# A change to a kernel

A Trainium2 kernel in raw Bass. Each change is traced through the code before it is run; then its result is given, and at the end why.

## The inputs

From the reference program:

~~~python
D_MODEL = 2048
BATCH = 1
SEQ = 256
DEPTH = 1
CHUNK = 64
HEAD_DIM = 64
SWA_HEADS = (D_MODEL // 2) // HEAD_DIM
SWA_KV_HEADS = 2
SWA_GROUP = SWA_HEADS // SWA_KV_HEADS
WINDOW = 128
WINDOW_CHUNKS = WINDOW // CHUNK
BAND = WINDOW_CHUNKS * CHUNK
SB_HEADS = (D_MODEL // 2) // HEAD_DIM
SB_BLOCK = 128
NUM_BUCKETS = 32
MAX_DISTANCE = 128
W_QA = SWA_HEADS * HEAD_DIM
W_KVA = SWA_KV_HEADS * HEAD_DIM
W_SB = SB_HEADS * HEAD_DIM
MIX_WIDTH = W_QA + W_SB
IN_WIDTH = W_QA + 2 * W_KVA + 3 * W_SB
SPLITS = (W_QA, W_QA + W_KVA, W_QA + 2 * W_KVA, W_QA + 2 * W_KVA + W_SB, W_QA + 2 * W_KVA + 2 * W_SB)
D_FF = -(-8 * D_MODEL // (3 * 256)) * 256
N_MOD = 6
EPS = 1e-6
kernel_name = "hybrid_swa_sink_stickbreak_adaln_block"
_drawn_inputs = setup_inputs
def setup_inputs(seed: int = 0) -> dict:
    key = jax.random.key(seed)
    ks = jax.random.split(key, 20)
    f32 = jnp.float32
    nrm = lambda k, shape, s: jax.random.normal(k, shape, f32) * s
    return {
        "x": nrm(ks[0], (BATCH, SEQ, D_MODEL), 1.0),
        "c": nrm(ks[1], (BATCH, D_MODEL), 1.0),
        "w_ada": nrm(ks[2], (DEPTH, D_MODEL, N_MOD * D_MODEL), 0.5 * D_MODEL ** -0.5),
        "b_ada": nrm(ks[3], (DEPTH, N_MOD * D_MODEL), 0.01),
        "g_mix": 1.0 + nrm(ks[4], (DEPTH, D_MODEL), 0.02),
        "w_in": nrm(ks[5], (DEPTH, D_MODEL, IN_WIDTH), D_MODEL ** -0.5),
        "b_in": nrm(ks[6], (DEPTH, IN_WIDTH), 0.02),
        "rel_bias": nrm(ks[7], (NUM_BUCKETS, SWA_HEADS), 0.5),
        "sinks": nrm(ks[8], (DEPTH, SWA_HEADS), 1.0),
        "g_out_a": 1.0 + nrm(ks[9], (DEPTH, W_QA), 0.02),
        "g_out_b": 1.0 + nrm(ks[10], (DEPTH, W_SB), 0.02),
        "w_o": nrm(ks[11], (DEPTH, MIX_WIDTH, D_MODEL), MIX_WIDTH ** -0.5),
        "b_o": nrm(ks[12], (DEPTH, D_MODEL), 0.02),
        "g_ffn": 1.0 + nrm(ks[13], (DEPTH, D_MODEL), 0.02),
        "w_gate": nrm(ks[14], (DEPTH, D_MODEL, D_FF), D_MODEL ** -0.5),
        "w_up": nrm(ks[15], (DEPTH, D_MODEL, D_FF), D_MODEL ** -0.5),
        "w_down": nrm(ks[16], (DEPTH, D_FF, D_MODEL), D_FF ** -0.5),
        "g_final": 1.0 + nrm(ks[17], (D_MODEL,), 0.02),
    }
def setup_inputs(seed=0):
    import zlib
    import numpy as np
    out = dict(_drawn_inputs(seed))
    spreads = {}
    factors = {'b_ada': 3.798,
     'g_mix': 8.0,
     'b_in': 3.714,
     'sinks': 8.0,
     'g_out_a': 8.0,
     'g_out_b': 8.0,
     'b_o': 8.0,
     'g_ffn': 8.0,
     'g_final': 2.838}
    for name, (base, spread) in spreads.items():
        noise = np.random.default_rng([zlib.crc32(name.encode()), seed]).standard_normal(out[name].shape)
        drawn = base * np.exp(spread * noise) if base else spread * noise
        out[name] = __import__('jax').numpy.asarray(drawn.astype(out[name].dtype))
    for name, factor in factors.items():
        out[name] = (out[name] * factor).astype(out[name].dtype)
    return out
~~~

## The kernel

This version passes the check below. Parts that the changes do not touch are left out, as marked.

~~~python
from contextlib import ExitStack
import math
import numpy as np
import concourse.bass as bass
from concourse import mybir
F32 = mybir.dt.float32
F32R = mybir.dt.float32r
BF16 = mybir.dt.bfloat16
ALU = mybir.AluOpType
ACT = mybir.ActivationFunctionType
P = 128
D = 2048
TOK = 256
NBLK = TOK // P
KC = D // P
FF = 5632
FC = FF // P
HEADS = 16
DH = 64
EPS = 1e-6
VECS = 89
SCALE = DH ** -0.5
NEG = -1e30
BUCKETS, MAX_DISTANCE, CHUNK = 32, 128, 64
REL = 2 * P + P - 1
QA, KA, VA, QS, KS, VS = 0, 1024, 1152, 1280, 2304, 3328
N = 512
HALF = 1024
GROUPS_IN = [("kvA", KA, "kv", 4), ("qA0", QA, "T", 8), ("qA1", QA + N, "T", 8),
             ("kS0", KS, "T", 8), ("qS0", QS, "T", 8), ("vS0", VS, "N", 8),
             ("kS1", KS + N, "T", 8), ("qS1", QS + N, "T", 8), ("vS1", VS + N, "N", 8)]
IN_SLOTS = sum(g[3] for g in GROUPS_IN)
OUT_SLOTS = 2 * 4 * 4
MAIN = IN_SLOTS + OUT_SLOTS
EARLY = 10
SUM2_AFTER = 5
ORDER = ([(0, 0), (0, 1)] + [(g, s) for g in (1, 2) for s in range(4)] + [(0, 2), (0, 3)]
         + [(g, s) for g in (1, 2) for s in range(4, 8)]
         + [(g, s) for g in range(3, len(GROUPS_IN)) for s in range(GROUPS_IN[g][3])]
         + [(len(GROUPS_IN) + n, s) for n in range(OUT_SLOTS // 4) for s in range(4)])
END = [max(t for t in range(MAIN) if ORDER[t][0] == g) + 1 for g in range(len(GROUPS_IN) + OUT_SLOTS // 4)]
RING = 4
AHEAD = 3
F_ITERS = FF // N
F_SLOTS = 16
DOWN_BASE = MAIN + F_ITERS * F_SLOTS
DOWN_SLOTS = FC // 2
ADA_RING1 = 8
ADA_RING = 2
PIECE = (0, 2, 1, 3) + tuple(range(4, 12))
ADA_ITERS = 8
Z = 3
START = [17 + 2 * n for n in range(24)] + [65, 67, 69, 71, 72, 74, 76, 77]
STEP2, STEP3 = 3, 5
def heads_at(slot, lag):
    return [n for n in range(2 * HEADS) if START[n] + lag == slot]
def group_at(slot):
    g, s = ORDER[slot]
    return g, s, GROUPS_IN[g][3] if g < len(GROUPS_IN) else 4
def ended_in(slot, kinds):
    return [g for g, group in enumerate(GROUPS_IN) if END[g] == slot + 1 and group[2] in kinds]
def ada_tiles(slot):
    double = (10, 12, 14, 16, 20, 24, 27, 30, 36, 40, 44, 50)
    n = slot - EARLY + sum(d < slot for d in double)
    return [k for k in range(n, n + 1 + (slot in double)) if k < 6 * KC]
T_JOBS = ([(22, "gate1", 0), (23, "gate1", 1), (37, "gate1", 2), (38, "gate1", 3), (53, "col", 6)]
          + [(56 + j, "oA", j) for j in range(4)]
          + [(70, "oB", 0), (72, "col", 7), (74, "oB", 1), (77, "oB", 2), (83, "oB", 3), (85, "col", 8), (96, "col", 9)])
T0 = 5
def t_jobs_after(slot):
    return [(i, kind, j) for i, (at, kind, j) in enumerate(T_JOBS) if at == slot]
def fills_until(kind, index):
    return T0 + next(i for i, job in enumerate(T_JOBS) if job[1:] == (kind, index)) + 1
OA_DONE_SLOT = 53
OB_DONE_SLOT = 83
MEAN_LAG, INV_LAG, REFINE_LAG = 2, 3, 4
BO_LOAD_SLOT = 62
BO_AT = {64: 0, 66: 1, 68: 2, 70: 3}
SCALE2_SLOT = 98
X2_AT = {91: [0, 1], 95: [2, 3], 99: [4, 5]}
def build(nc, x, c, w_ada, b_ada, g_mix, w_in, b_in, rel_bias, sinks, g_out_a, g_out_b, w_o, b_o,
          g_ffn, w_gate, w_up, w_down, g_final, ident_c, flip_c, tri_c, causal_c, band_c, onehot_c, out):
    x_d = x.rearrange("b (t p) d -> p (b t) d", p=P)
    out_d = out.rearrange("b (t p) d -> p (b t) d", p=P)
    w_ada, w_in, w_o, w_gate, w_up, w_down = (
        w.rearrange("l (k p) n -> p (l k) n", p=P) for w in (w_ada, w_in, w_o, w_gate, w_up, w_down))
    def over_partitions(row_ap):
        return row_ap.partition_broadcast(P)
    with ExitStack() as ctx:
        def sb(name, shape, dt=F32, stack=ctx):
            return stack.enter_context(nc.sbuf_tensor(name, shape, dt))
        def sem(name):
            return ctx.enter_context(nc.semaphore(name))
# ... lines 94 to 110 left out
        stage = sb("stage", [P, 2, N])
        ident = sb("ident", [P, P])
        ones = sb("ones", [P, P])
        cols = sb("cols", [P, P])
        mods = sb("mods", [P, 6, KC])
        c_act = sb("c_act", [P, KC])
        scale1 = sb("scale1", [P, KC])
        scale2 = sb("scale2", [P, KC])
# ... lines 119 to 121 left out
        with ExitStack() as a:
            with ExitStack() as s:
                ada1 = sb("ada1", [P, ADA_RING1, HALF], F32, s)
                flip = sb("flip", [P, P], F32, s)
                band = sb("band", [P, 2 * P], F32, s)
# ... lines 127 to 159 left out
            sink = sb("sink", [P, HEADS], F32, a)
            rowmax = sb("rowmax", [P, HEADS, NBLK], F32, a)
            negmax = sb("negmax", [P, HEADS, NBLK], F32, a)
            den = sb("den", [P, HEADS, NBLK], F32, a)
            sink_part = sb("sink_part", [P, HEADS, NBLK], F32, a)
            diag = gated[:, 0:NBLK * P].rearrange("p (b n) -> p b n", b=NBLK)
            causal = gated[:, 2 * P:3 * P]
            vecs = gated[:, 3 * P:4 * P]
            junk = bias[:, 12:16, :].rearrange("p h j -> p (h j)")
        hid_hi = sb("hid_hi", [P, FC, TOK], F32R)
        hid_lo = sb("hid_lo", [P, FC, TOK], F32R)
        table_d = nc.dram_tensor("table_d", [HEADS, REL + 1], F32, kind="Internal")
        gemm = ctx.enter_context(nc.psum_tensor("gemm", [P, 4, N], F32))
        zb = ctx.enter_context(nc.psum_tensor("zb", [P, Z, N], F32))
        tb = ctx.enter_context(nc.psum_tensor("tb", [P, N], F32))
        vecs_in = sem("vecs_in")
        const_in = sem("const_in")
        x_in = sem("x_in")
        vb_in = sem("vb_in")
        raw_in = [sem(f"raw_in{i}") for i in range(RING)]
        ada1_in = [sem(f"ada1_in{i}") for i in range(ADA_RING1)]
        ada_in = [sem(f"ada_in{i}") for i in range(ADA_RING)]
        hi_made = sem("hi_made")
        lo_made = sem("lo_made")
        slot_used = sem("slot_used")
        act_evicted = sem("act_evicted")
        dve_evicted = sem("dve_evicted")
        acc_clear = sem("acc_clear")
        acc_seed = sem("acc_seed")
        ada_used = sem("ada_used")
        tb_full = sem("tb_full")
        tb_empty = sem("tb_empty")
        zb_full = sem("zb_full")
        zb_empty = sem("zb_empty")
        fills_made = sem("fills_made")
        cast_made = sem("cast_made")
        cols_made = sem("cols_made")
        c_made = sem("c_made")
        ssq_made = sem("ssq_made")
        mean_made = sem("mean_made")
# ... lines 200 to 239 left out
        N_IN = len(GROUPS_IN)
        V_IN = [g for g, s in enumerate(GROUPS_IN) if s[2] == "N"]
        A_IN = [g for g, s in enumerate(GROUPS_IN) if s[2] == "T"]
        PAIRS_X, PAIRS_O = KC // 2, 4
        PART_A, PART_B, PART_2 = PAIRS_X, PAIRS_X + PAIRS_O, PAIRS_X + 2 * PAIRS_O
        ACT_MAIN = len(A_IN) + 1
        DVE_MAIN = len(V_IN) + 1 + 8
        def wait_banks(eng, g):
            if g == 0:
                eng.wait_ge(zb_empty, PAIRS_X + HEADS // 2)
            if g < 3:
                return
            o = g - 2
            if o < N_IN and GROUPS_IN[o][2] != "N":
                eng.wait_ge(act_evicted, sum(1 for k in range(o + 1) if GROUPS_IN[k][2] != "N"))
            if o >= N_IN or GROUPS_IN[o][2] != "T":
                eng.wait_ge(dve_evicted, sum(1 for k in range(o + 1) if k >= N_IN or GROUPS_IN[k][2] != "T"))
        def banks(g):
            return 2 * (g % 2)
        block = ctx.enter_context(nc.Block())
        @block.sync
        def _(sp):
            def load_first(k):
                q, kc = divmod(k, KC)
                sp.dma_start(ada1[:, k % ADA_RING1, :], w_ada[:, kc, PIECE[q] * HALF:(PIECE[q] + 1) * HALF]
                             ).then_inc(ada1_in[k % ADA_RING1], 16)
            for k in range(ADA_RING1):
                load_first(k)
            for dst, src in ((tri[:], tri_c), (causal, causal_c), (flip[:], flip_c), (band[:], band_c),
                             (onehot[:], onehot_c), (rel_sb[:], rel_bias)):
                sp.dma_start(dst, src).then_inc(const_in, 16)
            for b in range(NBLK):
                sp.dma_start(resid[:, b, :], x_d[:, b, :]).then_inc(x_in, 16)
            def load_raw(t):
                g, s, _ = group_at(t)
                if t >= RING:
                    sp.wait_ge(lo_made, t - RING + 1)
                r = t % RING
                if g == 0:
                    src = w_in[:, 4 * s:4 * s + 4, KA:KA + 2 * P]
                    dst = raw[:, r, :].rearrange("p (k n) -> p k n", k=4)
                elif g < N_IN:
                    col = GROUPS_IN[g][1]
                    src = w_in[:, 2 * s:2 * s + 2, col:col + N]
                    dst = raw[:, r, :].rearrange("p (k n) -> p k n", k=2)
                else:
                    half, n = divmod(g - N_IN, 4)
                    src = w_o[:, 8 * half + 2 * s:8 * half + 2 * s + 2, n * N:(n + 1) * N]
                    dst = raw[:, r, :].rearrange("p (k n) -> p k n", k=2)
                sp.dma_start(dst, src).then_inc(raw_in[r], 16)
            def load_ada(k):
                q, kc = 4 + k // KC, k % KC
                if k >= ADA_RING:
                    sp.wait_ge(ada_used, 64 + k - ADA_RING + 1)
                sp.dma_start(ada[:, k % ADA_RING, :], w_ada[:, kc, q * HALF:(q + 1) * HALF]
                             ).then_inc(ada_in[k % ADA_RING], 16)
            between = {24: range(RING), 41: [4], 42: [5], 43: [6], 46: [7], 49: [8], 51: [9], 53: [10], 55: [11], 57: [12]}
            for k in range(ADA_RING1, 4 * KC):
                sp.wait_ge(ada_used, k - ADA_RING1 + 1)
                load_first(k)
                for t in between.get(k, []):
                    load_raw(t)
            sp.dma_start(bvS[:], over_partitions(b_in[0, VS:VS + 1024])).then_inc(vb_in, 16)
            sp.dma_start(bvA[:], over_partitions(b_in[0, VA:VA + P])).then_inc(vb_in, 16)
            sp.dma_start(sink[:], over_partitions(sinks[0, :])).then_inc(vb_in, 16)
            for t in range(EARLY + AHEAD, EARLY + RING + AHEAD):
                load_raw(t)
                if t < EARLY + AHEAD + ADA_RING:
                    load_ada(t - EARLY - AHEAD)
            for t in range(EARLY, MAIN):
# ... lines 310 to 314 left out
                if t == BO_LOAD_SLOT:
                    sp.wait_ge(tb_full, fills_until("oA", 3))
                    sp.wait_ge(ssq_made, 4)
                    sp.dma_start(bo[:], over_partitions(b_o[0, :])).then_inc(bo_in, 16)
            def gate_up(first, end, half):
                with sp.Fori(0, end - first) as i:
                    for k in range(F_SLOTS):
                        w, s = (w_gate, k) if k < 8 else (w_up, k - 8)
                        sp.wait_ge(lo_made, i * F_SLOTS + (MAIN + first * F_SLOTS + k - RING + 1))
                        sp.dma_start(raw[:, k % RING, :].rearrange("p (k n) -> p k n", k=2),
                                     w[:, 2 * s:2 * s + 2, bass.ds(i * N + first * N, N)]
                                     ).then_inc(raw_in[k % RING], 16)
                        if half is not None and k % 4 == 0:
                            j = k // 4
                            sp.wait_ge(ada_used, i * 4 + (160 + KC * half + j - ADA_RING + 1))
                            sp.dma_start(ada[:, j % ADA_RING, :],
                                         w_ada[:, bass.ds(i * 4 + j, 1), (10 + half) * HALF:(11 + half) * HALF]
                                         .rearrange("p k n -> p (k n)")).then_inc(ada_in[j % ADA_RING], 16)
            gate_up(0, 4, 0)
            gate_up(4, 8, 1)
            gate_up(8, F_ITERS, None)
            with sp.Fori(0, 2) as i:
                for s in range(2 * DOWN_SLOTS):
                    g, ss = divmod(s, DOWN_SLOTS)
                    sp.wait_ge(lo_made, i * (2 * DOWN_SLOTS) + (DOWN_BASE + s - RING + 1))
                    sp.dma_start(raw[:, s % RING, :].rearrange("p (k n) -> p k n", k=2),
                                 w_down[:, 2 * ss:2 * ss + 2, bass.ds(i * (2 * N) + g * N, N)]
                                 ).then_inc(raw_in[s % RING], 16)
            sp.wait_ge(fin_made, 2)
            sp.dma_start(out_d[:, 0, 0:3 * N], fin[:, 0, 0:3 * N]).then_inc(stored, 16)
            sp.wait_ge(fin1_made, 1)
            sp.dma_start(out_d[:, 1, :], fin[:, 1, :]).then_inc(stored, 16)
            sp.wait_ge(fin_made, 3)
            sp.dma_start(out_d[:, 0, 3 * N:4 * N], fin[:, 0, 3 * N:4 * N]).then_inc(stored, 16)
            sp.wait_ge(stored, 16 * 3)
        @block.gpsimd
        def _(pool):
            nc.gpsimd.memset(ones[:], 1.0).then_inc(fills_made, 1)
            nc.gpsimd.memset(negones[:], -1.0).then_inc(fills_made, 1)
            for q in range(12):
                if 2 <= q < 6:
                    pool.wait_ge(tb_full, q)
                elif q >= 6:
                    pool.wait_ge(tb_full, fills_until(*{4: ("gate1", 1), 5: ("gate1", 3)}.get(q - 2, ("col", q - 2))))
                nc.gpsimd.memset(acc[:, q % 2, :], 0.0).then_inc(acc_clear, 1)
                pool.wait_ge(acc_clear, q + 1)
                pool.dma_start(acc[0:1, q % 2, :], b_ada[:, PIECE[q] * HALF:(PIECE[q] + 1) * HALF]).then_inc(acc_seed, 16)
                pool.wait_ge(acc_seed, 16 * (q + 1))
            pool.wait_ge(slot_used, DOWN_BASE)
            pool.dma_start(gfin[:], over_partitions(g_final)).then_inc(gfin_in, 16)
        @block.tensor
        def _(pe):
            mm, tr = nc.tensor.matmul, nc.tensor.transpose
            pe.wait_ge(vecs_in, 16 * 10)
            tr(tb[:, 0:VECS], vecs[0:VECS, :], ident[0:VECS, 0:VECS]).then_inc(tb_full, 1)
            pe.wait_ge(const_in, 16 * 6)
            mm(zb[0:HEADS, 0, 0:REL + 1], rel_sb[:], onehot[:], start=True, stop=True).then_inc(zb_full, 1)
            for j in range(PAIRS_X):
                if j == 0:
                    pe.wait_ge(diag_made, 2)
                    pe.wait_ge(x_in, 32)
                if j >= 2:
                    pe.wait_ge(zb_empty, j - 1)
                for cc in range(2):
                    for b in range(NBLK):
                        last = mm(zb[:, (1 + j) % Z, cc * TOK + b * P:cc * TOK + (b + 1) * P],
                                  resid[:, b, (2 * j + cc) * P:(2 * j + cc + 1) * P], diag[:, b, :],
                                  start=True, stop=True, skip_group_check=True)
                last.then_inc(zb_full, 1)
            pe.wait_ge(rows_in, 16)
            pe.wait_ge(cast_made, 3)
            for j in range(HEADS // 2):
                pe.wait_ge(zb_empty, PAIRS_X + j - 1)
                bank = (1 + PAIRS_X + j) % Z
                mm(zb[:, bank, :], flip[:], table_rows[:, 2 * j:2 * j + 2, :], start=True, stop=False)
                mm(zb[:, bank, :], ident_bf[:], band_bf[:].unsqueeze(1).broadcast_to([P, 2, 2 * P]),
                   start=False, stop=True).then_inc(zb_full, 1)
            def sum_cols(q):
                for n in range(8):
                    last = mm(tb[:, n:n + 1], acc[:, q % 2, n * P:(n + 1) * P], ones[:, 0:1],
                              start=True, stop=True, skip_group_check=True)
                return last
            pe.wait_ge(fills_made, 2)
            def first_sum(q):
                pe.wait_ge(ada_used, (q + 1) * KC)
                pe.wait_ge(tb_empty, q + 1)
                sum_cols(q).then_inc(tb_full, 1)
            for q in range(2):
                first_sum(q)
            def tokens_out(g, r, kcs, first, last_kc, hi, lo, width=N, base=0, wbase=0, wstep=N):
                for j, kc in enumerate(kcs):
                    for b in range(NBLK):
                        o = gemm[:, banks(g) + b, 0:width] if width == N else zb[:, 2, b * width:(b + 1) * width]
                        a_hi, a_lo = hi[:, kc, b * P:(b + 1) * P], lo[:, kc, b * P:(b + 1) * P]
                        h = w_hi[:, r, wbase + j * wstep:wbase + j * wstep + width]
                        l = w_lo[:, r, wbase + j * wstep:wbase + j * wstep + width]
                        st = first and j == 0 and (width == N or b == 0)
                        mm(o, a_hi, h, start=st, stop=False, skip_group_check=True)
                        mm(o, a_lo, h, start=False, stop=False, skip_group_check=True)
                        end = mm(o, a_hi, l, start=False, stop=(last_kc and j == len(kcs) - 1), skip_group_check=True)
                return end
            def columns_out(g, r, kcs, first, last_kc, hi, lo, ntiles=4, wstep=N):
                for j, kc in enumerate(kcs):
                    for n in range(ntiles):
                        o = (zb[:, 1, 0:TOK] if ntiles == 1 else
                             gemm[:, banks(g) + n // 2, (n % 2) * TOK:(n % 2 + 1) * TOK])
                        h = w_hi[:, r, j * wstep + n * P:j * wstep + (n + 1) * P]
                        l = w_lo[:, r, j * wstep + n * P:j * wstep + (n + 1) * P]
                        st = first and j == 0 and n % 2 == 0
                        mm(o, h, hi[:, kc, :], start=st, stop=False, skip_group_check=True)
                        mm(o, h, lo[:, kc, :], start=False, stop=False, skip_group_check=True)
                        end = mm(o, l, hi[:, kc, :], start=False, stop=(last_kc and j == len(kcs) - 1), skip_group_check=True)
                return end
# ... lines 428 to 511 left out
            def t_job(i, kind, j):
                pe.wait_ge(tb_empty, T0 + i)
                if kind == "gate1":
                    q = 4 + j // 2
# ... lines 516 to 520 left out
                else:
# ... lines 522 to 526 left out
                    for cc in range(2):
                        for b in range(NBLK):
                            last = tr(tb[:, cc * TOK + b * P:cc * TOK + (b + 1) * P],
                                      o[:, b, (2 * j + cc) * P:(2 * j + cc + 1) * P], ident[:])
                last.then_inc(tb_full, 1)
            def x2_transposed(j):
                pe.wait_ge(dve_evicted, DVE_MAIN - 3 + j // 2)
                if j < Z:
                    pe.wait_ge(kept, 2 * HEADS)
                else:
                    pe.wait_ge(zb_empty, PAIRS_X + 8 + j - Z + 1)
                for cc in range(2):
                    for b in range(NBLK):
                        last = tr(zb[:, j % Z, cc * TOK + b * P:cc * TOK + (b + 1) * P],
                                  resid[:, b, (2 * j + cc) * P:(2 * j + cc + 1) * P], ident[:])
                last.then_inc(zb_full, 1)
            for t in range(EARLY):
# ... lines 544 to 576 left out
            pe.wait_ge(ada_used, 12 * KC)
            pe.wait_ge(tb_empty, T0 + len(T_JOBS))
            for j in range(4):
                mm(zb[:, j, :] if j < Z else tb[:], ones[:], acc[:, j // 2, (j % 2) * N:(j % 2 + 1) * N],
                   start=True, stop=True).then_inc(gate2_made, 1)
            pe.wait_ge(stage_free, F_ITERS + 1)
            with pe.Fori(0, 2) as i:
                for s in range(2 * DOWN_SLOTS):
                    g, ss = divmod(s, DOWN_SLOTS)
                    if ss == 0:
                        pe.wait_ge(down_free, i * 4 + (2 * g + 2))
                    pe.wait_ge(lo_made, i * (2 * DOWN_SLOTS) + (DOWN_BASE + s + 1))
                    tokens_out(g, s % RING, range(2 * ss, 2 * ss + 2), ss == 0, ss == DOWN_SLOTS - 1, hid_hi, hid_lo
                               ).then_inc(slot_used, 1)
        @block.scalar
        def _(act):
            A = nc.scalar.activation
            act.dma_start(ident[:], ident_c).then_inc(vecs_in, 16)
            rows = lambda v: v.rearrange("l (r p) -> (l r) p", p=P)
            row = 0
            for src in (rows(c), rows(g_mix), rows(g_ffn), rows(g_out_a), rows(g_out_b),
                        rows(b_in[:, QS:QS + 1024]), rows(b_in[:, KS:KS + 1024]), rows(b_in[:, QA:QA + 1024]),
                        rows(b_in[:, KA:KA + P])):
                act.dma_start(vecs[row:row + src.shape[0], :], src).then_inc(vecs_in, 16)
                row += src.shape[0]
            act.sem_inc(gate_free, 1)
            act.wait_ge(tb_full, 1)
            A(cols[:, 0:VECS], tb[:, 0:VECS], ACT.Copy).then_inc(cols_made, 1)
            act.wait_ge(cols_made, 1)
            act.sem_inc(tb_empty, 1)
            A(c_act[:], cols[:, 0:16], ACT.Silu).then_inc(c_made, 1)
            nc.scalar.preload_act_table_set("natural_log_exp_and_others")
            A(qbias[:, 0:8], cols[:, 64:72], ACT.Copy, scale=SCALE).then_inc(c_made, 1)
            A(qbias[:, 8:16], cols[:, 80:88], ACT.Copy, scale=SCALE).then_inc(c_made, 1)
            act.wait_ge(zb_full, 1)
            A(yT[0:HEADS, 0:2, :].rearrange("p a b -> p (a b)")[:, 0:REL + 1], zb[0:HEADS, 0, 0:REL + 1],
              ACT.Copy).then_inc(table_kept, 1)
            act.wait_ge(table_kept, 1)
            act.dma_start(table_d.ap(), yT[0:HEADS, 0:2, :].rearrange("p a b -> p (a b)")[:, 0:REL + 1]).then_inc(table_out, 16)
            act.wait_ge(table_out, 16)
            act.dma_start(table_rows[:], bass.AP(table_d, 0, [[1, P], [REL + 1, HEADS], [1, 2 * P]])).then_inc(rows_in, 16)
            def first_inv_rms(n):
                v, y = stat[:, 6 * n:6 * n + 2], stat[:, 6 * n + 2:6 * n + 4]
                act.wait_ge(mean_made, n + 1)
                A(y, v, ACT.Ln).then_inc(lns_made, 1)
                act.wait_ge(lns_made, n + 1)
                A(y, y, ACT.Exp, scale=-0.5).then_inc(inv_made, 1)
            act.wait_ge(x_in, 32)
            for b in range(NBLK):
                A(yT[:, 8 * b:8 * b + 8, :].rearrange("p a b -> p (a b)"), resid[:, b, :], ACT.Square,
                  accum_out=ssq[:, 0, b, 0:1]).then_inc(ssq_made, 1)
            first_inv_rms(0)
            for j in range(PAIRS_X):
                act.wait_ge(zb_full, 2 + j)
                A(yT[:, 2 * j:2 * j + 2, :], zb[:, (1 + j) % Z, :].rearrange("p (a b) -> p a b", a=2),
                  ACT.Copy).then_inc(zb_empty, 1)
            for j in range(HEADS // 2):
                act.wait_ge(zb_full, 2 + PAIRS_X + j)
                A(bias[:, 2 * j:2 * j + 2, :], zb[:, (1 + PAIRS_X + j) % Z, :].rearrange("p (a b) -> p a b", a=2),
                  ACT.Copy).then_inc(zb_empty, 1)
            def first_take(q):
                act.wait_ge(tb_full, 2 + q)
                piece, half = divmod(PIECE[q], 2)
                A(mods[:, piece, half * 8:(half + 1) * 8], tb[:, 0:8], ACT.Copy).then_inc(tb_empty, 1)
            for q in range(2):
                first_take(q)
            def split_pair(j, pair, src, scale, shift, hi, release=None):
                if j >= 2:
                    act.wait_ge(part_lo, j - 1)
                for cc in range(2):
                    k = 2 * pair + cc
                    A(stage[:, j % 2, cc * TOK:(cc + 1) * TOK], src(cc), ACT.Identity, scale=scale[:, k:k + 1],
                      bias=0.0 if shift is None else shift[:, k:k + 1]).then_inc(part_full, 1)
                act.wait_ge(part_full, 2 * j + 2)
                if release is not None:
                    act.sem_inc(release, 1)
                A(hi[:, 2 * pair:2 * pair + 2, :], stage[:, j % 2, :].rearrange("p (a b) -> p a b", a=2),
                  ACT.Copy).then_inc(part_hi, 1)
            def high(r, loaded, used):
                act.wait_ge(raw_in[r], loaded)
                if used is not None:
                    act.wait_ge(slot_used, used)
                A(w_hi[:, r, :], raw[:, r, :], ACT.Copy).then_inc(hi_made, 1)
            def high_main(t):
                high(t % RING, 16 * (t // RING + 1), t - RING + 1 if t >= RING else None)
# ... lines 662 to 664 left out
            for j in range(PAIRS_X // 2):
                split_pair(j, j, lambda cc: yT[:, 2 * j + cc, :], scale1, mods[:, 0, :], act_hi)
            for t in range(RING, EARLY + AHEAD):
                high_main(t)
# ... lines 669 to 672 left out
            for j in range(PAIRS_X // 2, PAIRS_X):
                split_pair(j, j, lambda cc: yT[:, 2 * j + cc, :], scale1, mods[:, 0, :], act_hi)
            def evict(g):
                kind = GROUPS_IN[g][2]
                name = GROUPS_IN[g][0]
                act.wait_ge(slot_used, END[g])
                if kind == "kv":
                    A(kA[0:DH, 0, :], zb[0:DH, 1, 0:TOK], ACT.Identity, bias=cols[0:DH, 88:89])
                    A(kA[DH:P, 1, :], zb[DH:P, 1, 0:TOK], ACT.Identity, bias=cols[DH:P, 88:89]).then_inc(act_evicted, 1)
                    act.wait_ge(act_evicted, 1)
                    act.dma_start(kA[DH:P, 0, :], kA[0:DH, 0, :]).then_inc(kA_in, 16)
# ... lines 684 to 687 left out
                for n in range(4):
                    src = gemm[:, banks(g) + n // 2, (n % 2) * TOK:(n % 2 + 1) * TOK]
                    col = 4 * int(name[-1]) + n
                    if name[0] == "q":
                        b = qbias[:, (8 if name[1] == "A" else 0) + col:(8 if name[1] == "A" else 0) + col + 1]
                        last = A(dst[:, first + n, :], src, ACT.Identity, bias=b, scale=SCALE)
                    else:
                        last = A(dst[:, first + n, :], src, ACT.Identity, bias=cols[:, 72 + col:73 + col])
                last.then_inc(act_evicted, 1)
            def softmax_exp(n):
                act.wait_ge(shifted, n + 1)
                pr = prob[:, n % Z, :]
                A(pr[:, 0:P], pr[:, 0:P], ACT.Exp, bias=negmax[:, n, 0:1], accum_out=den[:, n, 0:1])
                A(pr[:, P:3 * P], pr[:, P:3 * P], ACT.Exp, bias=negmax[:, n, 1:2],
                  accum_out=den[:, n, 1:2]).then_inc(exped, 1)
            def softplus(n):
                pr = prob[:, n % Z, :]
                act.wait_ge(scored, n + 1)
                A(pr, zb[:, n % Z, 0:3 * P], ACT.Abs).then_inc(absed, 1)
                act.wait_ge(absed, n - HEADS + 1)
                A(pr, pr, ACT.Exp, scale=-1.0).then_inc(exped, 1)
                act.wait_ge(exped, n + 1)
                A(pr, pr, ACT.Ln, bias=1.0).then_inc(logged, 1)
            def keep(n):
                act.wait_ge(valued, n + 1)
                o, h = (oA, n) if n < HEADS else (oB, n - HEADS)
                A(o[:, :, h, :], zb[:, n % Z, 3 * P:4 * P].rearrange("p (b d) -> p b d", b=NBLK), ACT.Copy).then_inc(kept, 1)
            def weights_out(n):
                act.wait_ge(second, n + 1)
                A(probT[:, n % Z, :], zb[:, n % Z, 0:3 * P], ACT.Copy if n < HEADS else ACT.Exp).then_inc(probs, 1)
            def t_take(i, kind, j):
                act.wait_ge(tb_full, T0 + i + 1)
                if kind == "gate1":
                    A(gate1[:, j * N:(j + 1) * N], tb[:], ACT.Copy).then_inc(tb_empty, 1)
                elif kind == "col":
                    A(mods[:, j // 2, (j % 2) * 8:(j % 2 + 1) * 8], tb[:, 0:8], ACT.Copy).then_inc(tb_empty, 1)
                else:
                    base, g0, hi = (PART_A, 48, oTa_hi) if kind == "oA" else (PART_B, 56, oTb_hi)
                    if kind == "oB" and j == 0:
                        act.wait_ge(slot_used, IN_SLOTS)
                    split_pair(base + j, j, lambda cc: tb[:, cc * TOK:(cc + 1) * TOK], cols[:, g0:g0 + 8], None, hi, tb_empty)
            sums = 2
            def squares(row, b, src, col=0, out=junk):
                nonlocal sums
                act.wait_ge(ssq_made, sums)
                sums += 1
                A(out[:, 0:src.shape[1]], src, ACT.Square,
                  accum_out=ssq[:, row, b, col:col + 1]).then_inc(ssq_made, 1)
            def x2_take(j):
                act.wait_ge(zb_full, 2 + PAIRS_X + HEADS // 2 + j)
                A(yT[:, 2 * j:2 * j + 2, :], zb[:, j % Z, :].rearrange("p (a b) -> p a b", a=2), ACT.Copy).then_inc(zb_empty, 1)
            def x2_squares(n):
                act.wait_ge(dve_evicted, DVE_MAIN - 3 + n)
                for b in range(NBLK):
                    squares(3, b, resid[:, b, n * N:(n + 1) * N], n, probT[:].rearrange("p z j -> p (z j)"))
# ... lines 743 to 782 left out
            with act.Fori(0, F_ITERS) as i:
                for k in range(F_SLOTS):
                    t = MAIN + k + AHEAD
                    high(t % RING, i * (4 * F_SLOTS) + 16 * (t // RING + 1), i * F_SLOTS + (t - RING + 1))
                    if k == 7:
                        act.wait_ge(slot_used, i * F_SLOTS + (MAIN + 8))
                        act.wait_ge(stage_free, i + 1)
                        A(stage[:], gemm[:, 0:2, :], ACT.Silu).then_inc(gate_free, 1)
                act.wait_ge(up_free, i + 2)
                A(hid_hi[:, bass.ds(i * 4, 4), :], stage[:].rearrange("p a (b t) -> p (a b) t", b=2),
                  ACT.Copy).then_inc(hid_high, 1)
            for j in range(4):
                act.wait_ge(gate2_made, 4)
                last = A(acc[:, j // 2, (j % 2) * N:(j % 2 + 1) * N], zb[:, j, :] if j < Z else tb[:], ACT.Copy)
            last.then_inc(gate2_kept, 1)
            with act.Fori(0, (4 * DOWN_SLOTS - AHEAD - 1) // RING) as i:
                for k in range(RING):
                    t = DOWN_BASE + k + AHEAD
                    high(t % RING, i * 16 + 16 * (t // RING + 1), i * RING + (t - RING + 1))
            nc.scalar.preload_act_table_set("natural_log_exp_and_others")
            t = DOWN_BASE + 4 * DOWN_SLOTS - 1
            high(t % RING, 16 * (t // RING + 1), t - RING + 1)
# ... lines 805 to 811 left out
            act.wait_ge(norm_made, 1)
            A(fin[:, 1, 0:3 * N], fin[:, 1, 0:3 * N], ACT.Copy, scale=stat[:, 25:26]).then_inc(fin1_made, 1)
        @block.vector
        def _(dve):
            V = nc.vector
            links = 0
            norms = 0
            def link(ins):
                nonlocal links
                links += 1
                ins.then_inc(chained, 1)
                dve.wait_ge(chained, links)
            def mean_square(s, sums, width):
                V.tensor_scalar(stat[:, s:s + 2], sums, 1.0 / width, EPS, ALU.mult, ALU.add).then_inc(mean_made, 1)
            def refine(s):
                nonlocal norms
                norms += 1
                v, y, t = (stat[:, s + 2 * j:s + 2 * j + 2] for j in range(3))
                dve.wait_ge(inv_made, norms)
                link(V.scalar_tensor_tensor(t, y, -0.5, y, ALU.mult, ALU.mult))
                link(V.tensor_tensor(t, t, v, ALU.mult))
                link(V.scalar_tensor_tensor(v, t, 1.5, y, ALU.add, ALU.mult))
            def inv_rms(s, sums, width):
                mean_square(s, sums, width)
                refine(s)
            dve.sem_inc(up_free, 1)
            dve.sem_inc(stage_free, 1)
            dve.sem_inc(down_free, 4)
            dve.wait_ge(c_made, 1)
            def add_tile(q, kc, w, first_wait, before):
                if kc == 0:
                    dve.wait_ge(acc_seed, first_wait)
                else:
                    dve.wait_ge(ada_used, before)
                V.scalar_tensor_tensor(acc[:, q % 2, :], w, c_act[:, kc:kc + 1], acc[:, q % 2, :],
                                       ALU.mult, ALU.add).then_inc(ada_used, 1)
            for k in range(KC):
                dve.wait_ge(ada1_in[k % ADA_RING1], 16 * (k // ADA_RING1 + 1))
                add_tile(0, k, ada1[:, k % ADA_RING1, :], 16, k)
            dve.wait_ge(const_in, 16 * 6)
            V.tensor_copy(ident_bf[:], ident[:]).then_inc(cast_made, 1)
            V.tensor_copy(causal_bf[:], causal).then_inc(cast_made, 1)
            V.tensor_copy(band_bf[:], band[:]).then_inc(cast_made, 1)
            dve.wait_ge(ssq_made, 2)
            inv_rms(0, ssq[:, 0, :, 0], D)
            for b in range(NBLK):
                V.tensor_scalar(diag[:, b, :], ident[:], stat[:, b:b + 1], None, ALU.mult).then_inc(diag_made, 1)
            def low(r, made, used):
                dve.wait_ge(hi_made, made)
                if used is not None:
                    dve.wait_ge(slot_used, used)
                V.tensor_tensor(w_lo[:, r, :], raw[:, r, :], w_hi[:, r, :].bitcast(F32), ALU.subtract).then_inc(lo_made, 1)
            def low_pair(j, pair, hi, lo):
                dve.wait_ge(part_hi, j + 1)
                V.tensor_tensor(lo[:, 2 * pair:2 * pair + 2, :], stage[:, j % 2, :].rearrange("p (a b) -> p a b", a=2),
                                hi[:, 2 * pair:2 * pair + 2, :].bitcast(F32), ALU.subtract).then_inc(part_lo, 1)
            def low_main(t):
                low(t % RING, t + 1, t - RING + 1 if t >= RING else None)
            def scale_first(h):
                dve.wait_ge(tb_empty, 3 + 2 * h)
                V.scalar_tensor_tensor(scale1[:, 8 * h:8 * h + 8], mods[:, 1, 8 * h:8 * h + 8], 1.0,
                                       cols[:, 16 + 8 * h:24 + 8 * h], ALU.add, ALU.mult).then_inc(scale_made, 1)
            dve.wait_ge(acc_seed, 16 * 2)
            with dve.Fori(0, KC // ADA_RING1) as i:
                for k in range(ADA_RING1):
                    dve.wait_ge(ada1_in[k], i * 16 + 16 * (KC // ADA_RING1 + 1))
                    dve.wait_ge(ada_used, i * ADA_RING1 + (KC + k))
                    V.scalar_tensor_tensor(acc[:, 1, :], ada1[:, k, :], c_act[:, bass.ds(i * ADA_RING1 + k, 1)],
                                           acc[:, 1, :], ALU.mult, ALU.add).then_inc(ada_used, 1)
            for t in range(AHEAD):
                low_main(t)
            low_at = {5: 3, 9: 4, 11: 5, 13: 6, 15: 7, 17: 8, 19: 9, 22: 10, 24: 11, 26: 12}
            for k in range(2 * KC):
                dve.wait_ge(ada1_in[k % ADA_RING1], 16 * ((2 * KC + k) // ADA_RING1 + 1))
                q = 2 + k // KC
                add_tile(q, k % KC, ada1[:, k % ADA_RING1, :], 16 * (q + 1), 2 * KC + k)
                if k == 0:
                    scale_first(0)
# ... lines 890 to 897 left out
            def evict(g):
                dve.wait_ge(slot_used, END[g])
                for b in range(NBLK):
                    if g == 0:
                        last = V.tensor_tensor(vA[:, b, :], zb[:, 2, b * P:(b + 1) * P], bvA[:], ALU.add)
                    else:
                        dst, col = (vS0, 0) if g == 5 else (vS1, N)
                        last = V.tensor_tensor(dst[:, b, :], gemm[:, banks(g) + b, :], bvS[:, col:col + N], ALU.add)
                last.then_inc(dve_evicted, 1)
            def add_output(g):
                n = (g - N_IN) % 4
                dve.wait_ge(slot_used, END[g])
                s = 6 if g < N_IN + 4 else 12
                for b in range(NBLK):
                    link(V.scalar_tensor_tensor(gated[:], gemm[:, banks(g) + b, :], stat[:, s + b:s + b + 1],
                                                gate1[:, n * N:(n + 1) * N], ALU.mult, ALU.mult))
                    rs = resid[:, b, n * N:(n + 1) * N]
                    link(V.tensor_tensor(rs, rs, gated[:], ALU.add))
                dve.sem_inc(dve_evicted, 1)
            def shift(n):
                dve.wait_ge(scored, n + 1)
                z, pr = zb[:, n % Z, :], prob[:, n % Z, :]
                V.tensor_tensor_reduce(pr[:, 0:P], z[:, 0:P], bias[:, n, P:2 * P], 1.0, sink[:, n:n + 1],
                                       ALU.add, ALU.max, rowmax[:, n, 0:1])
                V.tensor_tensor_reduce(pr[:, P:3 * P], z[:, P:3 * P], bias[:, n, :], 1.0, sink[:, n:n + 1],
                                       ALU.add, ALU.max, rowmax[:, n, 1:2]).then_inc(maxed, 1)
                dve.wait_ge(maxed, n + 1)
                V.tensor_scalar(negmax[:, n, :], rowmax[:, n, :], -1.0, None, ALU.mult).then_inc(shifted, 1)
            def softplus_end(n):
                dve.wait_ge(logged, n - HEADS + 1)
                pr = prob[:, n % Z, :]
                V.scalar_tensor_tensor(pr, zb[:, n % Z, 0:3 * P], 0.0, pr, ALU.max, ALU.add).then_inc(broken, 1)
            for u in range(EARLY, MAIN):
# ... lines 931 to 951 left out
                if u in BO_AT:
                    if BO_AT[u] == 0:
                        dve.wait_ge(bo_in, 16)
                        dve.wait_ge(tb_empty, fills_until("gate1", 3))
                    part = slice(BO_AT[u] * N, (BO_AT[u] + 1) * N)
                    link(V.tensor_tensor(bo[:, part], bo[:, part], gate1[:, part], ALU.mult))
# ... lines 958 to 960 left out
                for done, row, s in ((OA_DONE_SLOT, 1, 6), (OB_DONE_SLOT, 2, 12)):
                    if u == done + MEAN_LAG:
                        dve.wait_ge(ssq_made, 2 * row + 2)
                        mean_square(s, ssq[:, row, :, 0], HALF)
                    if u == done + REFINE_LAG:
# ... lines 966 to 973 left out
                if u == SCALE2_SLOT:
                    dve.wait_ge(tb_empty, T0 + len(T_JOBS))
                    V.scalar_tensor_tensor(scale2[:], mods[:, 4, :], 1.0, cols[:, 32:48], ALU.add, ALU.mult).then_inc(scale_made, 1)
                if u >= IN_SLOTS and (u - IN_SLOTS) % 4 == 3:
                    add_output(group_at(u)[0])
# ... lines 979 to 981 left out
            for b in range(NBLK):
                V.tensor_scalar(diag[:, b, :], ident[:], stat[:, 18 + b:19 + b], None, ALU.mult).then_inc(diag_made, 1)
            dve.wait_ge(scale_made, 3)
            dve.wait_ge(zb_full, 2 + PAIRS_X + HEADS // 2 + PAIRS_X)
            def scaled(j):
                dve.wait_ge(zb_empty, PAIRS_X + 8 + j + 1)
                for k in (2 * j, 2 * j + 1):
                    V.scalar_tensor_tensor(yT[:, k, :], yT[:, k, :], scale2[:, k:k + 1], zb[:, 0, 0:TOK],
                                           ALU.mult, ALU.mult).then_inc(x2_scaled, 1)
            def low_x2(j):
                dve.wait_ge(part_hi, PART_2 + j + 1)
                dve.wait_ge(x2_scaled, 2 * j + 2)
                for k in (2 * j, 2 * j + 1):
                    last = V.scalar_tensor_tensor(act_lo[:, k, :], yT[:, k, :], mods[:, 3, k:k + 1],
                                                  act_hi[:, k, :].bitcast(F32), ALU.add, ALU.subtract)
                last.then_inc(part_lo, 1)
# ... lines 998 to 1045 left out
            def last_group(b):
                V.scalar_tensor_tensor(fin[:, b, 3 * N:4 * N], resid[:, b, 3 * N:4 * N], stat[:, 24 + b:25 + b],
                                       gfin[:, 3 * N:4 * N], ALU.mult, ALU.mult).then_inc(fin_made, 1)
# ... lines 1049 to 1054 left out
    ident = (i == j).astype(f)
# ... lines 1056 to 1070 left out
_INS = ["x", "c", "w_ada", "b_ada", "g_mix", "w_in", "b_in", "rel_bias", "sinks", "g_out_a", "g_out_b", "w_o",
        "b_o", "g_ffn", "w_gate", "w_up", "w_down", "g_final"]
def kernel(**inputs):
# ... lines 1074 to 1079 left out
    for name, a in given.items():
        arrays[f"in_{name}"] = a
        args[name] = nc.dram_tensor(f"in_{name}", a.shape, mybir.dt.from_np(a.dtype), kind="ExternalInput").ap()
    out = nc.dram_tensor("out_dram", (1, TOK, D), F32, kind="ExternalOutput").ap()
# ... lines 1084 to 1087 left out
~~~

## The check

Each version is built for the chip and then run in the instruction-level simulator with its race detector on. The run must end, and the outputs must be finite and agree with the reference within bounds. A version can fail by a data race, a semaphore race, a deadlock, NaN or inf, wrong values, a read of memory that it has not written, or a refusal by the build. The simulator fills memory that was never written with NaN and refuses most reads of bytes that still belong to an earlier tile.

## Change 1, to the kernel above

~~~diff
--- before.py
+++ after.py
@@ -34,8 +34,8 @@
 MAIN = IN_SLOTS + OUT_SLOTS
 EARLY = 10
 SUM2_AFTER = 5
-ORDER = ([(0, 0), (0, 1)] + [(g, s) for g in (1, 2) for s in range(4)] + [(0, 2), (0, 3)]
-         + [(g, s) for g in (1, 2) for s in range(4, 8)]
+ORDER = ([(0, 0), (0, 1)] + [(g, s) for g in (1, 2) for s in range(4)]
+         + [(1, 4), (0, 2), (2, 4), (0, 3), (1, 5), (1, 6), (1, 7), (2, 5), (2, 6), (2, 7)]
          + [(g, s) for g in range(3, len(GROUPS_IN)) for s in range(GROUPS_IN[g][3])]
          + [(len(GROUPS_IN) + n, s) for n in range(OUT_SLOTS // 4) for s in range(4)])
 END = [max(t for t in range(MAIN) if ORDER[t][0] == g) + 1 for g in range(len(GROUPS_IN) + OUT_SLOTS // 4)]
@@ -66,7 +66,7 @@
 T_JOBS = ([(22, "gate1", 0), (23, "gate1", 1), (37, "gate1", 2), (38, "gate1", 3), (53, "col", 6)]
           + [(56 + j, "oA", j) for j in range(4)]
           + [(70, "oB", 0), (72, "col", 7), (74, "oB", 1), (77, "oB", 2), (83, "oB", 3), (85, "col", 8), (96, "col", 9)])
-T0 = 5
+T0 = 6
 def t_jobs_after(slot):
     return [(i, kind, j) for i, (at, kind, j) in enumerate(T_JOBS) if at == slot]
 def fills_until(kind, index):
@@ -263,7 +263,18 @@
                 q, kc = divmod(k, KC)
                 sp.dma_start(ada1[:, k % ADA_RING1, :], w_ada[:, kc, PIECE[q] * HALF:(PIECE[q] + 1) * HALF]
                              ).then_inc(ada1_in[k % ADA_RING1], 16)
-            for k in range(ADA_RING1):
+            sp.dma_start(ident[:], ident_c).then_inc(vecs_in, 16)
+            rows = lambda v: v.rearrange("l (r p) -> (l r) p", p=P)
+            sp.dma_start(vecs[0:KC, :], rows(c)).then_inc(vecs_in, 16)
+            for k in range(3):
+                load_first(k)
+            row = KC
+            for src in (rows(g_mix), rows(g_ffn), rows(g_out_a), rows(g_out_b),
+                        rows(b_in[:, QS:QS + 1024]), rows(b_in[:, KS:KS + 1024]), rows(b_in[:, QA:QA + 1024]),
+                        rows(b_in[:, KA:KA + P])):
+                sp.dma_start(vecs[row:row + src.shape[0], :], src).then_inc(vecs_in, 16)
+                row += src.shape[0]
+            for k in range(3, ADA_RING1):
                 load_first(k)
             for dst, src in ((tri[:], tri_c), (causal, causal_c), (flip[:], flip_c), (band[:], band_c),
                              (onehot[:], onehot_c), (rel_sb[:], rel_bias)):
@@ -353,7 +364,7 @@
             nc.gpsimd.memset(negones[:], -1.0).then_inc(fills_made, 1)
             for q in range(12):
                 if 2 <= q < 6:
-                    pool.wait_ge(tb_full, q)
+                    pool.wait_ge(tb_full, q + 1)
                 elif q >= 6:
                     pool.wait_ge(tb_full, fills_until(*{4: ("gate1", 1), 5: ("gate1", 3)}.get(q - 2, ("col", q - 2))))
                 nc.gpsimd.memset(acc[:, q % 2, :], 0.0).then_inc(acc_clear, 1)
@@ -365,7 +376,10 @@
         @block.tensor
         def _(pe):
             mm, tr = nc.tensor.matmul, nc.tensor.transpose
+            pe.wait_ge(vecs_in, 16 * 2)
+            tr(tb[:, 0:KC], vecs[0:KC, :], ident[0:KC, 0:KC]).then_inc(tb_full, 1)
             pe.wait_ge(vecs_in, 16 * 10)
+            pe.wait_ge(tb_empty, 1)
             tr(tb[:, 0:VECS], vecs[0:VECS, :], ident[0:VECS, 0:VECS]).then_inc(tb_full, 1)
             pe.wait_ge(const_in, 16 * 6)
             mm(zb[0:HEADS, 0, 0:REL + 1], rel_sb[:], onehot[:], start=True, stop=True).then_inc(zb_full, 1)
@@ -397,7 +411,7 @@
             pe.wait_ge(fills_made, 2)
             def first_sum(q):
                 pe.wait_ge(ada_used, (q + 1) * KC)
-                pe.wait_ge(tb_empty, q + 1)
+                pe.wait_ge(tb_empty, q + 2)
                 sum_cols(q).then_inc(tb_full, 1)
             for q in range(2):
                 first_sum(q)
@@ -591,21 +605,17 @@
         @block.scalar
         def _(act):
             A = nc.scalar.activation
-            act.dma_start(ident[:], ident_c).then_inc(vecs_in, 16)
-            rows = lambda v: v.rearrange("l (r p) -> (l r) p", p=P)
-            row = 0
-            for src in (rows(c), rows(g_mix), rows(g_ffn), rows(g_out_a), rows(g_out_b),
-                        rows(b_in[:, QS:QS + 1024]), rows(b_in[:, KS:KS + 1024]), rows(b_in[:, QA:QA + 1024]),
-                        rows(b_in[:, KA:KA + P])):
-                act.dma_start(vecs[row:row + src.shape[0], :], src).then_inc(vecs_in, 16)
-                row += src.shape[0]
+            nc.scalar.preload_act_table(ACT.Silu)
             act.sem_inc(gate_free, 1)
             act.wait_ge(tb_full, 1)
-            A(cols[:, 0:VECS], tb[:, 0:VECS], ACT.Copy).then_inc(cols_made, 1)
+            A(c_act[:], tb[:, 0:KC], ACT.Silu).then_inc(c_made, 1)
+            nc.scalar.preload_act_table_set("natural_log_exp_and_others")
+            act.wait_ge(c_made, 1)
+            act.sem_inc(tb_empty, 1)
+            act.wait_ge(tb_full, 2)
+            A(cols[:, KC:VECS], tb[:, KC:VECS], ACT.Copy).then_inc(cols_made, 1)
             act.wait_ge(cols_made, 1)
             act.sem_inc(tb_empty, 1)
-            A(c_act[:], cols[:, 0:16], ACT.Silu).then_inc(c_made, 1)
-            nc.scalar.preload_act_table_set("natural_log_exp_and_others")
             A(qbias[:, 0:8], cols[:, 64:72], ACT.Copy, scale=SCALE).then_inc(c_made, 1)
             A(qbias[:, 8:16], cols[:, 80:88], ACT.Copy, scale=SCALE).then_inc(c_made, 1)
             act.wait_ge(zb_full, 1)
@@ -635,7 +645,7 @@
                 A(bias[:, 2 * j:2 * j + 2, :], zb[:, (1 + PAIRS_X + j) % Z, :].rearrange("p (a b) -> p a b", a=2),
                   ACT.Copy).then_inc(zb_empty, 1)
             def first_take(q):
-                act.wait_ge(tb_full, 2 + q)
+                act.wait_ge(tb_full, 3 + q)
                 piece, half = divmod(PIECE[q], 2)
                 A(mods[:, piece, half * 8:(half + 1) * 8], tb[:, 0:8], ACT.Copy).then_inc(tb_empty, 1)
             for q in range(2):
@@ -868,7 +878,7 @@
             def low_main(t):
                 low(t % RING, t + 1, t - RING + 1 if t >= RING else None)
             def scale_first(h):
-                dve.wait_ge(tb_empty, 3 + 2 * h)
+                dve.wait_ge(tb_empty, 4 + 2 * h)
                 V.scalar_tensor_tensor(scale1[:, 8 * h:8 * h + 8], mods[:, 1, 8 * h:8 * h + 8], 1.0,
                                        cols[:, 16 + 8 * h:24 + 8 * h], ALU.add, ALU.mult).then_inc(scale_made, 1)
             dve.wait_ge(acc_seed, 16 * 2)
~~~

### Trace

1. The diff in order.
- `ORDER`: slots 10 to 19 are rearranged between groups 0, 1 and 2, which moves `END[0]` and `END[1]`.
- `T0`: 5 to 6, the base count of `tb_full`/`tb_empty` for the transpose jobs.
- Sync: takes over the ten `vecs_in` DMAs (`ident`, `c`, then three `load_first`, then eight more rows).
- Pool: `pool.wait_ge(tb_full, q + 1)`.
- Tensor: a new transpose of `vecs[0:KC]` into `tb[:, 0:KC]` after `vecs_in >= 32`; the full transpose now also waits `tb_empty >= 1`; `first_sum` waits `q + 2`.
- Scalar: its `vecs_in` DMAs are removed, Silu reads `tb` directly, the copy to `cols` skips columns 0 to 15, a preload for Silu is added and `preload_act_table_set` moves.
- `first_take` waits `3 + q`; `scale_first` waits `4 + 2 * h`.

2. `ORDER` by hand. Slots 0-1 are (0,0),(0,1); 2-5 are (1,0..3); 6-9 are (2,0..3). New: 10 (1,4), 11 (0,2), 12 (2,4), 13 (0,3), 14-16 (1,5..7), 17-19 (2,5..7). All 20 pairs occur once, and `MAIN` is unchanged. `END[0]` goes 12 to 14, `END[1]` 16 to 17, `END[2]` stays 20. Loads and groups both go through `group_at`, so data and consumer move together. Group 0 ends before group 1, and group 1 before group 2, so `act_evicted` still counts in group order, as `wait_banks` assumes: for g = 3, o = 1, the count is 2 (groups 0 and 1).

3. Banks under the interleave. Does group 0 meet groups 1 or 2 in a bank? Group 0 writes `zb[:, 1]` and `zb[:, 2]`; groups 1 and 2 use `gemm` banks 2-3 and 0-1 through `2 * (g % 2)`. They are disjoint, so an accumulation begun in one is not cleared by `start` of another.

4. Head 0 begins at `START[0]` = 17, with group 1 ending in slot 16. Whether `score` waits for the eviction of `qA0`, and whether head 1 waits for group 0 to leave `zb` bank 1, is left out. The activation pairs: slot 10 now needs pair 4, slot 11 pairs 4 and 5, slot 13 pairs 6 and 7. The waits for them in the slot body are also left out; nothing printed is contradicted.

5. `tb` counts. Fills are now: c transpose (1), full transpose (2), sums q = 0..3 (3 to 6), jobs from 7. `T0` = 6 agrees. `first_sum(0)` waits `tb_empty >= 2`, both early reads done; `first_take(0)` waits `tb_full >= 3`; pool at q = 2 waits 3, that is sum 0, and at q = 5 waits 6, sum 3. `scale_first(0)` waits 4: two early reads plus takes 0 and 1, and `PIECE[1]` = 2 is `mods[:, 1, 0:8]`. For h = 1 it waits 6, takes 2 and 3. Every printed shift by one is consistent.

6. Reuse of `tb` between the two transposes. The PE overwrites `tb` after `tb_empty >= 1`; Scalar raises that with `act.wait_ge(c_made, 1)` before `act.sem_inc(tb_empty, 1)`. Are other `c_made` increments able to satisfy it? The two `qbias` copies come later on the same engine, so only Silu can. The bank is ordered.

7. Moved reads. `cols[:, 0:16]` is no longer written. Printed readers start at column 16 (`cols[:, 16 + 8 * h:...]`), 32, 48, 56, 64, 72, 80 and 88, and `cols[:, KC:VECS]` covers 16 to 88. `c_act` is `[P, 16]`, and the transpose of 16 rows gives `[128, 16]`; Silu from PSUM is a legal ScalarE read. DVE waits `c_made >= 1`, which Silu still raises first. These bytes are all written.

8. Sync's new issue order. `ident` raises `vecs_in` by 16, `vecs[0:KC]` by 16, three `ada1` loads raise `ada1_in[0..2]`, then eight row DMAs each raise `vecs_in` by 16. Total 160. There is no wait on Sync between any of them, and none on the rest of `ada1`: slots 3 to 7 follow at once. No `ada1_in` count changes; the slot order is the same.

9. The early wait is `pe.wait_ge(vecs_in, 16 * 2)`. Which increments can meet 32? The intended ones are those of `ident` and `c`. But all ten DMAs share the semaphore, and the other eight are issued without waiting on PE, on `tb_full`, or on `vecs_in` itself. The later ones may therefore be in flight while the first two are still landing.

10. Does the queue order close this? The Trainium skill page on DMA says completion is not FIFO per issuing engine, and that two in-flight DMAs sharing a semaphore can let a wait pass before the earlier one has landed. It adds that an HWDGE DMA using only k engines has the sequencer write the remaining 16 − k at once. The 8-row DMAs such as `rows(g_out_a)` use at most 8 engines, and the last one, `rows(b_in[:, KA:KA + P])`, is a single row. So such DMAs raise the count early without any data of `ident` or `c`. The three 512 KiB `ada1` loads between them delay but order nothing.

11. Does the program elsewhere lean on such partial counts? Among the full waits are `vecs_in >= 160`, `const_in >= 96` and `x_in >= 32`, each the total of its issued DMAs. `acc_seed` is waited to `16 * (q + 1)` by Pool before the next seed, and the `ada1_in`, `ada_in` and `raw_in` semaphores are per slot, with a reuse waiting on the consumer. None of these is a partial count over DMAs issued together. The old code waited only at 160, met by all ten. The new 32 is the only printed wait of that shape.

12. Consequence. The transpose reading `vecs[0:KC]` and `ident[0:KC, 0:KC]` is ordered behind those two DMAs only by the ambiguous count, so a data race or stale operand is possible behind it. The ambiguity in the wait itself is present on every schedule, because increments 3 to 10 are not ordered after the wait.

13. Remaining places. Removing the DMAs from Scalar removes no wait. The `vecs` and `ident` destinations have no earlier user. `vecs` is `gated[:, 3 * P:4 * P]` and `causal` is `gated[:, 2 * P:3 * P]`, disjoint columns. The second transpose waits 160 and is sound. `preload_act_table(ACT.Silu)` is a builder call whose definition is not shown; nothing printed speaks against it.

14. Weighing. The renumbering of `tb`, the new group order and the moved reads hold in the printed lines. The fault is `pe.wait_ge(vecs_in, 16 * 2)` on a semaphore that eight more unordered DMAs also raise. It is the first wait on the PE, so it is met before anything else. The forecast is a semaphore race there; a data race on `vecs`/`ident` is its less direct form, and a pass would require the checker to treat one queue's DMA completions as ordered.

Verdict before the run: it fails with a semaphore race (chance of passing: 12 in 100).

### Result

The version failed with a semaphore race.

~~~text
SemaphoreRace: PE (I-1432) waits for semaphore $100 vecs_in >= 32, which can be met by SP (I-52) (incremented it to 16), SP (I-53) (incremented it to 32) and also by SP (I-57) (incremented it to 48), SP (I-58) (incremented it to 64): on hardware the wait may pass after either.
~~~

## Trying a fix

Steps 9 and 10 found it: PE's `vecs_in >= 32` should count SP's I-52 and I-53, the `ident` and `c` loads, but I-57 and I-58, evidently the `g_mix` and `g_ffn` rows, can meet it too. The early pair needs its own semaphore.

~~~diff
--- before.py
+++ after.py
@@ -174,4 +174,5 @@
         tb = ctx.enter_context(nc.psum_tensor("tb", [P, N], F32))
         vecs_in = sem("vecs_in")
+        c_rows_in = sem("c_rows_in")
         const_in = sem("const_in")
         x_in = sem("x_in")
@@ -264,7 +265,7 @@
                 sp.dma_start(ada1[:, k % ADA_RING1, :], w_ada[:, kc, PIECE[q] * HALF:(PIECE[q] + 1) * HALF]
                              ).then_inc(ada1_in[k % ADA_RING1], 16)
-            sp.dma_start(ident[:], ident_c).then_inc(vecs_in, 16)
+            sp.dma_start(ident[:], ident_c).then_inc(c_rows_in, 16)
             rows = lambda v: v.rearrange("l (r p) -> (l r) p", p=P)
-            sp.dma_start(vecs[0:KC, :], rows(c)).then_inc(vecs_in, 16)
+            sp.dma_start(vecs[0:KC, :], rows(c)).then_inc(c_rows_in, 16)
             for k in range(3):
                 load_first(k)
@@ -377,7 +378,7 @@
         def _(pe):
             mm, tr = nc.tensor.matmul, nc.tensor.transpose
-            pe.wait_ge(vecs_in, 16 * 2)
+            pe.wait_ge(c_rows_in, 16 * 2)
             tr(tb[:, 0:KC], vecs[0:KC, :], ident[0:KC, 0:KC]).then_inc(tb_full, 1)
-            pe.wait_ge(vecs_in, 16 * 10)
+            pe.wait_ge(vecs_in, 16 * 8)
             pe.wait_ge(tb_empty, 1)
             tr(tb[:, 0:VECS], vecs[0:VECS, :], ident[0:VECS, 0:VECS]).then_inc(tb_full, 1)
~~~

Only two DMAs raise `c_rows_in`, so 32 is their total; the other eight give `vecs_in` exactly 128, and the second transpose follows both waits on PE. The early start and issue order stay. One semaphore is added, and a left-out wait for 160 would deadlock, though none is printed. The larger risk is a fault hidden behind this first PE wait, likely in the left-out slot bodies under the new `ORDER`. Chance of passing: 80 in 100.

The patched version passed the check.

The run confirms the repair under the simulator's race detector; the patched version was not run on a chip. The patch cures the fault: `c_rows_in` and `vecs_in` are each waited at their full total, 32 and 128. Nothing of the change is given up, and no order is added beyond what it intended. The pass rules out the deadlock and the hidden second fault that the forecast weighed. No other printed wait needs mending.

## Why change 1 failed

The rule is in the message ("the wait may pass after either") and in the Trainium skill's DMA page: completion is not FIFO per issuing engine, and DMAs in flight on one semaphore can fill each other's count.

Before the change, PE waited only at 160, the total of all ten.

A chip would be exposed too: by that page the transpose could read stale `vecs` or `ident`, giving a wrong `c_act`. That harm is not run.

The trace in hindsight. Step 9 decided it, by asking which increments can meet 32; step 10 supplied the page's rule. Steps 8 and 11 hold on the count: 2 + 8 DMAs make 160, and 32 is a partial count.

Step 10's inclusion of the single-row `b_in` DMA among those raising the count early is a guess: the page counts engines from the slowest non-size-1 dim, which may there be 128.

Step 12's reason is half of the rule: an increment that the wait did not count would also be safe if it were ordered after the counted ones, and here the other eight are ordered after neither.

Step 4 rested on left-out lines. The patched version leaves `ORDER` and `T0` as the failing one has them, so the doubts of steps 4 and 13 (activation pairs, `preload_act_table`) settle for the check. The possible data race of step 12 shares this cause, and the check reports none in the patched version.

To carry over. When a wait counts only some of the DMAs that share one semaphore, check that every increment it does not count is ordered after the wait or after the counted increments, or give the counted DMAs a semaphore of their own; issue order on one queue is not such an order.
